# Modulated attention, Fourier mixing and product-key expert layer with final norm

A Trainium2 kernel in raw Bass, and a series of changes to it. Each change is traced through the code, then its result is given.

The kernel runs five engine programs in one block and orders them with explicit semaphores; PSUM is the one tensor `ps` of eight banks. Phase one builds the modulation, attention and Fourier mix; phase two scores the product keys, builds dense gates for the four sample blocks in `gbuf` and stores them to `gates_d`. The expert phase then goes through `NGRP` = 32 groups of `GRP` = 4 expert tiles: the tensor engine multiplies high and low parts, the scalar engine applies Gelu, and the vector engine multiplies by the gates and adds eight PSUM partial sums per group into `acc`. Block 0, the prompt, instead uses expert rows fetched by indirect DMA into `rowr`, summed in `acc0`. At the end each block of `XF` receives its residual and final norm, and the sync engine stores it to `y` as `s_y` counts up.

## The inputs

The reference program's inputs, by name, type and shape:

~~~text
x_prompt: float32 [1, 128, 1024]
x_sample: float32 [1, 512, 1024]
cache_k: float32 [1, 1, 128, 4, 128]
cache_v: float32 [1, 1, 128, 4, 128]
c: float32 [1, 1024]
c_ctx: float32 [1024]
w_mod: float32 [1, 1024, 6144]
b_mod: float32 [1, 6144]
norm1_g: float32 [1, 1024]
w_in: float32 [1, 1024, 2048]
lam_q1: float32 [1, 64]
lam_k1: float32 [1, 64]
lam_q2: float32 [1, 64]
lam_k2: float32 [1, 64]
subln_g: float32 [1, 128]
w_fourier: float32 [1, 4, 128, 128]
w_out: float32 [1, 1024, 1024]
norm2_g: float32 [1, 1024]
w_query: float32 [1, 1024, 2048]
sub_keys: float32 [1, 8, 2, 128, 128]
expert_u: float32 [1, 16384, 1024]
expert_v: float32 [1, 16384, 1024]
final_g: float32 [1024]
~~~

## The kernel

This version passes the check below. Parts that the changes do not touch are left out, as marked.

~~~python
import math
from contextlib import ExitStack
import numpy as np
import concourse.bass as bass
from concourse import mybir
ds = bass.ds
P = 128
D = 1024
KD = D // P
NBLK = 5
NSMP = 4
H = 4
DH = 64
NC = 512
MOD_CH = 12
IN_CH = 4
OUT_CH = 2
KEYS_S = 640
PH = 8
TOPK = 16
NKEY = 128
SLOTS = PH * TOPK
LAM_INIT = 0.8 - 0.6 * math.exp(-0.3 * 0)
EPS = 1e-6
NEG = -3.0e38
WRING = 3
NB1 = NKEY
GRP = 4
NGRP = NB1 // GRP
TS = NSMP * P
ROWS = 8
RR = 4
ORDER = (1, 2, 3, 4, 0)
QUAD = 4
QUADS = P // QUAD
PARTS = 8
PART = QUADS // PARTS
# ... lines 38 to 63 left out
    def query(b, g):
        return [(("query", b, g), "act"), (("score", b, g), "dve")]
# ... lines 66 to 74 left out
    def __init__(self, jobs, nbanks):
        self.pos = {name: n for n, (name, _) in enumerate(jobs)}
        self.who = [w for _, w in jobs]
        self.nbanks = nbanks
        self.total = len(jobs)
    def emptied(self, n):
        return self.who[n], sum(w == self.who[n] for w in self.who[:n + 1])
    def count(self, who):
        return sum(w == who for w in self.who)
def program(nc, xall, condT, w_mod, b_mod, norm1_g, w_in, lam4, subln_g, w_fourier, w_out, norm2_g,
# ... lines 85 to 87 left out
    ALU, ACT, AX = mybir.AluOpType, mybir.ActivationFunctionType, mybir.AxisListType
    B1, B2 = Banks(_phase1_jobs(), 8), Banks(_phase2_jobs(), 4)
    ctx = ExitStack()
    with ctx:
        def sb(name, shape, dt=f32):
            return ctx.enter_context(nc.sbuf_tensor(name, shape, dt))
        def sem(name):
            return ctx.enter_context(nc.semaphore(name))
# ... lines 96 to 115 left out
        ARENA = 51200
        arena = sb("arena", [P, WO])
        with nc.sbuf_tensor("arena_w", [P, ARENA - WO], f32) as arena_w:
            pass
        def cutout(lo, n, rows=slice(0, P)):
            return arena[rows, lo:lo + n] if lo < WO else arena_w[rows, lo - WO:lo - WO + n]
        X = cutout(XO, 5120).rearrange("p (b d) -> p b d", b=NBLK)
        F = cutout(XO, 2560).rearrange("p (b n) -> p b n", b=NBLK)
# ... lines 124 to 128 left out
        HT = cutout(BO, 5120).rearrange("p (k t) -> p k t", k=KD)
# ... lines 130 to 134 left out
        M = cutout(MO, 6144).rearrange("p (c w d) -> p c w d", c=2, w=3)
# ... lines 136 to 160 left out
        XF = cutout(MO, 5120).rearrange("p (b d) -> p b d", b=NBLK)
# ... lines 162 to 179 left out
        V = creg[:, 5632:8704].rearrange("p (b n) -> p b n", b=6)
# ... lines 181 to 188 left out
        wf = creg[:, 14848:15360].rearrange("p (g n) -> p g n", g=4)
        x1_d = nc.dram_tensor("x1_scratch", (NBLK * P, D), f32, kind="Internal").ap()
        gates_d = nc.dram_tensor("gates_scratch", (NB1, P, TS), f32, kind="Internal").ap()
        ps = ctx.enter_context(nc.psum_tensor("ps", [P, 8, NC], f32))
        s_x = sem("s_x"); s_cond = sem("s_cond"); s_const = sem("s_const"); s_bmod = sem("s_bmod")
        s_gbc = sem("s_gbc"); s_kc = sem("s_kc"); s_vc = sem("s_vc"); s_rope = sem("s_rope")
        s_dft = sem("s_dft"); s_wf = sem("s_wf"); s_wq = sem("s_wq"); s_keys = sem("s_keys"); s_fing = sem("s_fing")
        s_chunk = [sem(f"s_chunk{i}") for i in range(WRING)]
        s_chunk_used = sem("s_chunk_used")
        s_xr = [sem(f"s_xr{b}") for b in range(NBLK)]
        s_out = sem("s_out")
        s_set = sem("s_set"); s_exps = sem("s_exps"); s_sil = sem("s_sil")
        s_lamsum = sem("s_lamsum"); s_lamexp = sem("s_lamexp"); s_lam = sem("s_lam")
        s_fill1 = sem("s_fill1"); s_act1 = sem("s_act1"); s_dve1 = sem("s_dve1")
        s_rows = sem("s_rows"); s_bc = sem("s_bc")
        s_sq1 = sem("s_sq1"); s_var1 = sem("s_var1"); s_rstd1 = sem("s_rstd1"); s_h1 = sem("s_h1"); s_mod2 = sem("s_mod2")
        s_head = sem("s_head")
        s_scores = sem("s_scores"); s_amax = sem("s_amax"); s_exp = sem("s_exp"); s_w = sem("s_w")
        s_wT = sem("s_wT"); s_wTc = sem("s_wTc"); s_pv = sem("s_pv"); s_praw = sem("s_praw"); s_asq = sem("s_asq"); s_avar = sem("s_avar")
        s_arstd = sem("s_arstd"); s_att = sem("s_att"); s_attT = sem("s_attT"); s_mix = sem("s_mix")
        s_fill2 = sem("s_fill2"); s_act2 = sem("s_act2"); s_dve2 = sem("s_dve2")
        s_x1 = sem("s_x1"); s_sq2 = sem("s_sq2"); s_var2 = sem("s_var2"); s_rstd2 = sem("s_rstd2"); s_h2 = sem("s_h2")
        s_top = sem("s_top"); s_gexp = sem("s_gexp"); s_idx = sem("s_idx"); s_gate = sem("s_gate")
        s_staged = sem("s_staged"); s_ix = sem("s_ix")
        s_spill = sem("s_spill"); s_xf = sem("s_xf"); s_wq7 = sem("s_wq7")
        s_sel = sem("s_sel"); s_selT = sem("s_selT"); s_diff = sem("s_diff"); s_dsq = sem("s_dsq"); s_lhs1 = sem("s_lhs1"); s_rhs1 = sem("s_rhs1")
        s_gq = sem("s_gq"); s_gev = sem("s_gev"); s_gout = [sem(f"s_gout{i}") for i in range(2)]
        s_hThi = sem("s_hThi"); s_hTlo = sem("s_hTlo"); s_acc0 = sem("s_acc0")
        s_uin = [sem(f"s_uin{i}") for i in range(2)]
        s_vin = [sem(f"s_vin{i}") for i in range(2)]
        s_gin = [sem(f"s_gin{i}") for i in range(4)]
        s_uhi = sem("s_uhi"); s_ulo = sem("s_ulo"); s_vhi = sem("s_vhi"); s_vlo = sem("s_vlo")
        s_a = sem("s_a"); s_ge = sem("s_ge"); s_c = sem("s_c"); s_chi = sem("s_chi"); s_clo = sem("s_clo")
        s_vb = sem("s_vb"); s_flush = sem("s_flush")
        s_row = [sem(f"s_row{i}") for i in range(RR)]
        s_used = sem("s_used"); s_gelu = sem("s_gelu"); s_coef = sem("s_coef")
        s_x2 = sem("s_x2"); s_sq3 = sem("s_sq3"); s_var3 = sem("s_var3"); s_rstd3 = sem("s_rstd3"); s_y = sem("s_y")
        s_step = sem("s_step"); s_accfree = sem("s_accfree"); s_setp = sem("s_setp")
        DFT_C = MOD_CH + IN_CH
        OUT_C = DFT_C + 1
        CHUNKS = OUT_C + OUT_CH
        IN_ORDER = {"k": 0, "q": 1, "v": 2, "f": 3}
        IN_COL = {"q": 0, "k": 1, "v": 2, "f": 3}
        w_mod_v = w_mod.rearrange("(k p) n -> p k n", p=P)
        w_in_v = w_in.rearrange("(k p) n -> p k n", p=P)
        w_out_v = w_out.rearrange("(k p) n -> p k n", p=P)
        dftS = chunk[:, DFT_C % WRING].rearrange("p (m s) n -> p m s n", m=2)
        w_query_v = w_query.rearrange("(k p) n -> p k n", p=P)
        UNITS = [(b, h) for b in range(NBLK) for h in range(H)]
        def seq(u):
            return 1 if u[0] else 0
        block = ctx.enter_context(nc.Block())
        @block.sync
        def _(sp):
            for i in range(CHUNKS):
                if i == 1:
                    sp.dma_start(X, xall.rearrange("(b p) d -> p b d", p=P)).then_inc(s_x, 16)
# ... lines 246 to 258 left out
                if i == DFT_C - 1:
                    sp.wait_ge(s_h1, NBLK)
                    sp.dma_start(dftC, dft_ch_d).then_inc(s_dft, 16)
                    sp.dma_start(wf, w_fourier).then_inc(s_dft, 16)
            sp.wait_ge(s_wT, len(UNITS))
            for b in range(NBLK):
                sp.dma_start(X[:, b], xall[b * P:(b + 1) * P, :]).then_inc(s_xr[b], 16)
            sp.wait_ge(s_mix, NBLK)
            sp.wait_ge(s_out, 32)
            sp.dma_start(wq, w_query_v[:, 0:7, :]).then_inc(s_wq, 16)
            sp.dma_start(wq7, w_query_v[:, 7, :]).then_inc(s_wq7, 16)
            sp.dma_start(keys, keysT).then_inc(s_keys, 16)
            for b in range(NBLK):
                sp.wait_ge(s_x1, 2 * (b + 1))
                sp.dma_start(x1_d[b * P:(b + 1) * P, :], X[:, b]).then_inc(s_spill, 16)
            def load_u(n, r):
                sp.dma_start(U_in[:, r], expert_uT[ds(n, 1)].rearrange("a p k n -> (a p) k n") if not isinstance(n, int)
                             else expert_uT[n]).then_inc(s_uin[r], 16)
            def load_v(n, r):
                sp.dma_start(V_in[:, r], expert_v[ds(n * P, P), :] if not isinstance(n, int)
                             else expert_v[n * P:(n + 1) * P, :]).then_inc(s_vin[r], 16)
            def load_gates(n, j):
                sp.dma_start(gate_in[:, j], gates_d[ds(n, 1)].rearrange("a p t -> (a p) t") if not isinstance(n, int)
                             else gates_d[n]).then_inc(s_gin[j], 16)
            for b in range(1, NBLK):
                for half in range(2):
                    if b == NBLK - 1 and half:
                        sp.wait_ge(s_fill2, B2.total)
                        for j in range(2):
                            load_u(j, j)
                    sp.wait_ge(s_gev, QUADS * (b - 1) + QUADS // 2 * (half + 1))
                    t0 = half * (P // 2)
                    sp.dma_start(gates_d[:, :, (b - 1) * P + t0:(b - 1) * P + t0 + P // 2].rearrange("i p t -> p i t"),
                                 gbuf[:, :, t0:t0 + P // 2]).then_inc(s_gout[half], 16)
            for half in range(2):
                sp.wait_ge(s_gout[half], 16 * NSMP)
            for j in range(2):
                load_v(j, j)
                load_gates(j, j)
            for j in range(2, GRP):
                sp.wait_ge(s_ulo, j - 1)
                load_u(j, j % 2)
                sp.wait_ge(s_vlo, j - 1)
                load_v(j, j % 2)
                load_gates(j, j)
            with sp.Fori(1, NGRP) as i:
                for j in range(GRP):
                    n = i * GRP + j
                    sp.wait_ge(s_ulo, n - 1)
                    load_u(n, j % 2)
                    sp.wait_ge(s_vlo, n - 1)
                    load_v(n, j % 2)
                    sp.wait_ge(s_c, n - 3)
                    load_gates(n, j)
            sp.dma_start(fing, final_g.unsqueeze(0).broadcast_to([P, D])).then_inc(s_fing, 16)
            sp.wait_ge(s_hTlo, 1)
            sp.dma_start(XF, x1_d.rearrange("(b p) d -> p b d", p=P)).then_inc(s_xf, 16)
            for b in range(NBLK):
                sp.wait_ge(s_y, b + 1)
                sp.dma_start(y[b * P:(b + 1) * P, :], XF[:, b]).then_inc(s_out, 16)
            sp.wait_ge(s_out, 16 * (NBLK + 2))
        @block.gpsimd
        def _(pool):
            pool.iota(iota[:, :], pattern=[[1, NKEY]], base=0, channel_multiplier=0,
                      allow_small_or_imprecise_dtypes=True).then_inc(s_setp, 1)
            pool.memset(powe[:, :], -0.5).then_inc(s_setp, 1)
            pool.wait_ge(s_setp, 2)
            def spread_mod(j):
                pool.wait_ge(s_rows, j + 1)
                part, half = j // 2, j % 2
                cols = slice(half * NC, (half + 1) * NC)
                for c in range(2):
                    if part < 2:
                        dst = M1[:, c, 1 - part, cols]
                    else:
                        dst = G2[:, c, cols] if part == 5 else M[:, c, {2: G1, 3: SH2, 4: SC2}[part], cols]
                    pool.partition_broadcast(dst, rows[32 * c:32 * c + 1, j % 2, :], P).then_inc(s_bc, 1)
            for j in range(4):
                spread_mod(j)
            pool.wait_ge(s_bc, 8)
            pool.wait_ge(s_var1, 1)
            pool.tensor_tensor(rstd[:, :], ss[:, :], powe[:, 0:NBLK], ALU.pow).then_inc(s_rstd1, 1)
            pool.wait_ge(s_rstd1, 1)
            for j in range(4, MOD_CH):
                spread_mod(j)
            pool.wait_ge(s_bc, 2 * MOD_CH)
            for b in range(NBLK):
                pool.wait_ge(s_avar, b + 1)
                pool.tensor_tensor(ss4[:, 1, :], ss4[:, 0, :], powe[:, 0:H], ALU.pow).then_inc(s_arstd, 1)
            for b in range(NBLK):
                pool.wait_ge(s_var2, b + 1)
                pool.tensor_tensor(rstd[:, b:b + 1], ss[:, b:b + 1], powe[:, 0:1], ALU.pow).then_inc(s_rstd2, 1)
            for b in range(1, NBLK):
                pool.wait_ge(s_selT, b)
                for p in range(QUADS):
                    q = (b - 1) * QUADS + p
                    if q >= LR:
                        pool.wait_ge(s_gq, q - LR + 1)
                    pool.tensor_tensor(lhs1[q % LR], iota[:, :].unsqueeze(1).broadcast_to([P, QUAD, NKEY]),
                                       selT[:, b % 2, 1, p * QUAD:(p + 1) * QUAD].unsqueeze(2).broadcast_to([P, QUAD, NKEY]),
                                       ALU.subtract).then_inc(s_diff, 1)
            def fetch(table, i, t, first, base):
                st = i * (ROWS // 2) + t
                if not first:
                    pool.wait_ge(s_used, 2 * st - 2)
                at = (i - base) * ROWS + 2 * t
                src = idx[:, ds(at, 2)] if not isinstance(i, int) else idx[:, at:at + 2]
                pool.tensor_copy(idxn[:, t % 2, :], src).then_inc(s_ix, 1)
                pool.wait_ge(s_ix, st + 1)
                pool.sem_inc(s_staged, 1)
                for r in range(2):
                    row = 2 * (t % 2) + r
                    pool.indirect_dma_start(
                        out=rowr[:, row, :], out_offset=None, in_=table,
                        in_offset=bass.IndirectOffsetOnAxis(ap=idxn[:, t % 2, r:r + 1], axis=0)
                    ).then_inc(s_row[row], 16)
            pool.wait_ge(s_idx, 1)
            pool.wait_ge(s_fill2, B2.total)
            for t in range(ROWS // 2):
                fetch(expert_u, 0, t, t < 2, 0)
            with pool.Fori(1, NGRP // 2) as i:
                for t in range(ROWS // 2):
                    fetch(expert_u, i, t, False, 0)
            with pool.Fori(NGRP // 2, NGRP) as i:
                for t in range(ROWS // 2):
                    fetch(expert_v, i, t, False, NGRP // 2)
            for b in range(NBLK):
                pool.wait_ge(s_var3, b + 1)
                pool.tensor_tensor(rstd[:, b:b + 1], ss[:, b:b + 1], powe[:, 0:1], ALU.pow).then_inc(s_rstd3, 1)
        @block.scalar
        def _(act):
            act.dma_start(cond[:, :, :], condT).then_inc(s_cond, 16)
            act.dma_start(bmod, b_mod).then_inc(s_bmod, 16)
            act.dma_start(ident[:, :], ident_d).then_inc(s_const, 16)
            act.dma_start(lamv[:, :, :], lam4.unsqueeze(0).broadcast_to([P, 4, DH])).then_inc(s_const, 16)
            act.dma_start(gsub[:, :], subln_g.unsqueeze(1)).then_inc(s_const, 16)
            act.dma_start(gbc[:, 0, :], norm1_g.unsqueeze(0).broadcast_to([P, D])).then_inc(s_gbc, 16)
            act.dma_start(gbc[:, 1, :], norm2_g.unsqueeze(0).broadcast_to([P, D])).then_inc(s_gbc, 16)
            act.dma_start(ktc, cache_k).then_inc(s_kc, 16)
            n = {"act": 0}
            def emptied1():
                return s_act1
            act.wait_ge(s_cond, 16)
            act.wait_ge(s_set, 1)
            act.activation(sil[:, :, 0:2], cond[:, :, :], ACT.Exp, scale=-1.0).then_inc(s_exps, 1)
            act.wait_ge(s_lamsum, 1)
            act.activation(lam[:, 2:4], lam[:, 0:2], ACT.Exp).then_inc(s_lamexp, 1)
            act.wait_ge(s_x, 16)
            for b in range(NBLK):
                if b:
                    act.wait_ge(s_sq1, b)
                act.activation(junk, X[:, b], ACT.Square, accum_out=ss[:, b:b + 1]).then_inc(s_sq1, 1)
            def bank1(*name):
                i = B1.pos[name]
                act.wait_ge(s_fill1, i + 1)
                return ps[:, i % 8, :]
            for j in range(MOD_CH):
# ... lines 416 to 419 left out
                act.wait_ge(s_rows, j + 1)
                act.nop().then_inc(s_act1, 1)
            def heads_out(name, dst):
                act.activation(dst, bank1(*name).rearrange("p (h t) -> p h t", h=H), ACT.Copy,
                               scale=DH ** -0.5 if name[1] == "q" else 1.0).then_inc(s_act1, 1)
            act.wait_ge(s_mod2, 1)
            act.wait_ge(s_h1, NBLK)
# ... lines 427 to 460 left out
            def mix_out(u):
                s, g = u
                src = bank1("fmix", s, g)
                if s == 0:
                    act.copy(mixT[:, 4 + g, 0:P], src[:, 0:P]).then_inc(s_act1, 1)
                else:
                    act.copy(mixT[:, 4 + g, P:NBLK * P], src).then_inc(s_act1, 1)
# ... lines 468 to 474 left out
            def keys_of(b):
                return P if b == 0 else KEYS_S // 2
# ... lines 477 to 487 left out
            def weights_out(i):
                b, h = UNITS[i]
                act.wait_ge(s_wT, i + 1)
                if i >= 2:
                    act.wait_ge(s_pv, i - 1)
                if b == 0:
                    act.copy(WtT[:, i % 2, 0, :], ps[:, 4, 0:P]).then_inc(s_wTc, 1)
                else:
                    act.copy(WtT[:, i % 2, 0:4, :], ps[:, 4, :].rearrange("p (s n) -> p s n", s=4))
                    act.copy(WtT[:, i % 2, 4, :], ps[:, 5, 0:P]).then_inc(s_wTc, 1)
# ... lines 498 to 507 left out
            def att_out(b):
                act.wait_ge(s_attT, b + 1)
                act.activation(mixT[:, 0:4, b * P:(b + 1) * P], ps[:, 7, :].rearrange("p (h t) -> p h t", h=H),
                               ACT.Copy, scale=lam[:, 7:8]).then_inc(s_mix, 1)
# ... lines 512 to 525 left out
            def bank2(*name):
                i = B2.pos[name]
                act.wait_ge(s_fill2, i + 1)
                return ps[:, i % 4, :]
# ... lines 530 to 534 left out
            def one_hot(q):
                act.wait_ge(s_diff, q + 1)
                act.activation(lhs1[q % LR], lhs1[q % LR], ACT.Square).then_inc(s_dsq, 1)
                act.wait_ge(s_dsq, q + 1)
                act.activation(lhs1[q % LR], lhs1[q % LR], ACT.Relu, bias=1.0, scale=-1.0).then_inc(s_lhs1, 1)
            def dense_gates(b, part):
                for p in range(part * PART, (part + 1) * PART):
                    q = (b - 1) * QUADS + p
                    act.wait_ge(s_gq, q + 1)
                    act.copy(gbuf[:, :, p * QUAD:(p + 1) * QUAD],
                             ps[:, 4 + q % 4, :].rearrange("p (t n) -> p n t", t=QUAD)).then_inc(s_gev, 1)
                    if p + LR - 1 < QUADS:
                        one_hot(q + LR - 1)
            def query_out(b, g):
                act.copy(qTq, bank2("query", b, g).rearrange("p (g t) -> p g t", g=4)).then_inc(s_act2, 1)
            def sel_out(b):
                act.copy(selT[:, b % 2], bank2("selT", b)[:, 0:3 * P].rearrange("p (w t) -> p w t", w=3)).then_inc(s_act2, 1)
                act.wait_ge(s_act2, B2.emptied(B2.pos[("selT", b)])[1])
                act.nop().then_inc(s_selT, 1)
                for p in range(LR - 1):
                    one_hot((b - 1) * QUADS + p)
            act.wait_ge(s_spill, 16 * NBLK)
            query_out(ORDER[0], 0)
            query_out(ORDER[0], 1)
            for n, b in enumerate(ORDER):
                if n:
                    sel_out(n)
                ahead = [(b, 2), (b, 3)] + ([(ORDER[n + 1], 0), (ORDER[n + 1], 1)] if n + 1 < NBLK else [])
                for part in range(PARTS):
                    if part % 2 and part // 2 < len(ahead):
                        query_out(*ahead[part // 2])
                    if part == PARTS - 3 and n + 1 == NBLK:
                        act.wait_ge(s_fill2, B2.total)
                        act.copy(hT_hi[:, :, :], h2T[:, :, P:]).then_inc(s_hThi, 1)
                    if part == PARTS - 2:
                        act.wait_ge(s_top, n + 1)
                        act.activation(top[:, :, :], top[:, :, :], ACT.Exp).then_inc(s_gexp, 1)
                    if n >= 2 and part in (0, PARTS // 2):
                        act.wait_ge(s_gout[2 * part // PARTS], 16 * (n - 1))
                    if n:
                        dense_gates(n, part)
            def split_u(n, r, k, first):
                act.wait_ge(s_uin[r], k)
                if not first:
                    act.wait_ge(s_a, n - 1)
                act.copy(U_hi[:, r], U_in[:, r]).then_inc(s_uhi, 1)
            def experts(i, first, last):
                for j in range(GRP):
                    n = i * GRP + j
                    if not (last and j == GRP - 1):
                        split_u(n + 1, (j + 1) % 2, 16 * (i * 2 + (j + 1) // 2 + 1), first and j == 0)
                    act.wait_ge(s_vin[j % 2], 16 * (i * 2 + j // 2 + 1))
                    if not first:
                        act.wait_ge(s_vb, 8 * i)
                    act.copy(V_hi[:, j], V_in[:, j % 2]).then_inc(s_vhi, 1)
                    act.wait_ge(s_a, n + 1)
                    if not (first and j < 2):
                        act.wait_ge(s_clo, n - 1)
                    act.activation(act_t[:, j % 2], ps[:, j % 2, :], ACT.Gelu).then_inc(s_ge, 1)
                    act.wait_ge(s_c, n + 1)
                    act.copy(C_hi[:, j], act_t[:, j % 2]).then_inc(s_chi, 1)
            split_u(0, 0, 16, True)
            experts(0, True, False)
            with act.Fori(1, NGRP // 2) as i:
                experts(i, False, False)
            act.wait_ge(s_used, SLOTS)
            act.activation(dots[:, :], dots[:, :], ACT.Gelu).then_inc(s_gelu, 1)
            with act.Fori(NGRP // 2, NGRP - 1) as i:
                experts(i, False, False)
            experts(NGRP - 1, False, True)
            for b in range(NBLK):
                act.wait_ge(s_x2, b + 1)
                act.activation(acc0 if b == 0 else acc[:, b - 1], XF[:, b], ACT.Square, accum_out=ss[:, b:b + 1]).then_inc(s_sq3, 1)
        @block.vector
        def _(dve):
            steps = [0]
            def link(ins):
                steps[0] += 1
                ins.then_inc(s_step, 1)
                dve.wait_ge(s_step, steps[0])
            link(dve.memset(sil[:, :, :], 0.0))
            dve.memset(ones[:, :], 1.0).then_inc(s_set, 1)
            dve.wait_ge(s_exps, 1)
            link(dve.tensor_scalar(sil[:, :, 0:2], sil[:, :, 0:2], 1.0, None, ALU.add))
            link(dve.reciprocal(sil[:, :, 0:2], sil[:, :, 0:2]))
            link(dve.tensor_tensor(cond[:, :, :], cond[:, :, :], sil[:, :, 0:2], ALU.mult))
            link(dve.memset(sil[:, :, 0:2], 0.0))
            link(dve.tensor_copy(sil[:, :, 0:1], cond[:, :, 0:1]))
            dve.tensor_copy(sil[:, :, 32:33], cond[:, :, 1:2]).then_inc(s_sil, 1)
            dve.wait_ge(s_const, 48)
            link(dve.tensor_tensor(lamv[:, 0:2, :], lamv[:, 0:2, :], lamv[:, 2:4, :], ALU.mult))
            dve.tensor_reduce(lam[:, 0:2], lamv[:, 0:2, :], AX.X, ALU.add).then_inc(s_lamsum, 1)
            dve.wait_ge(s_lamexp, 1)
            link(dve.tensor_tensor(lam[:, 4:5], lam[:, 3:4], lam[:, 2:3], ALU.subtract))
            link(dve.tensor_scalar(lam[:, 5:6], lam[:, 4:5], -LAM_INIT, None, ALU.add))
            dve.tensor_scalar(lam[:, 7:8], gsub[:, :], 1.0 - LAM_INIT, None, ALU.mult).then_inc(s_lam, 1)
            dve.wait_ge(s_sq1, NBLK)
            dve.tensor_scalar(ss[:, :], ss[:, :], 1.0 / D, EPS, ALU.mult, ALU.add).then_inc(s_var1, 1)
            dve.wait_ge(s_bc, 8)
            dve.wait_ge(s_gbc, 32)
# ... lines 635 to 638 left out
            for b in range(NBLK):
                c = min(b, 1)
                link(dve.scalar_tensor_tensor(out=H1[:, b], in0=X[:, b], scalar=rstd[:, b:b + 1],
                                              in1=M1[:, c, 0, :], op0=ALU.mult, op1=ALU.mult))
                dve.tensor_tensor(H1[:, b], H1[:, b], M1[:, c, 1, :], ALU.add).then_inc(s_h1, 1)
            dve.wait_ge(s_bc, 2 * MOD_CH)
            for c in range(2):
# ... lines 646 to 648 left out
            def bank1(*name):
                i = B1.pos[name]
                dve.wait_ge(s_fill1, i + 1)
                return ps[:, i % 8, :]
            def rope(c, b, count):
# ... lines 654 to 656 left out
                elif c == "q":
                    dve.wait_ge(s_fill1, B1.pos[("headT", "k", 3)] + 1)
                if count:
                    dve.wait_ge(s_dve1, count)
                out = heads[:, b % 2, :]
                zg = z.rearrange("p (g e) -> p g e", g=8)
                zs = z.rearrange("p (g w e) -> p g w e", g=16, w=2)
                t0 = ropet[:, 0, :].rearrange("p (g e) -> p g e", g=8)
                t1 = ropet[:, 1, :].rearrange("p (g u w e) -> p g u w e", g=8, u=2, w=2)
                zu = z.rearrange("p (g u w e) -> p g u w e", g=8, u=2, w=2)
                cos = ropec[:, 0, b - 1, :].unsqueeze(1).broadcast_to([P, 8, DH])
                sin = ropec[:, 1, b - 1, :].rearrange("p (u w e) -> p u w e", u=2, w=2)
                dve.tensor_tensor(t0, zg, cos, ALU.mult)
# ... lines 670 to 672 left out
                steps[0] += 1
                ins.then_inc(s_step, 1)
                dve.wait_ge(s_step, steps[0])
                dve.tensor_tensor(out, ropet[:, 0, :], ropet[:, 1, :], ALU.add).then_inc(s_dve1, 1)
            dve.wait_ge(s_rope, 32)
            count = 0
# ... lines 679 to 693 left out
            def neg_max(i):
                b, h = UNITS[i]
                z_, n_ = (1, P) if b == 0 else (2, KEYS_S // 2)
                for m in range(2):
                    dve.wait_ge(s_scores, 2 * i + m + 1)
                    if i >= 2:
                        dve.wait_ge(s_exp, 2 * (i - 2) + m + 1)
                    dve.tensor_reduce(amax[:, i % 2, m:m + 1], ps[:, 2 * m:2 * m + z_, 0:n_], AX.XY, ALU.max,
                                      negate=True).then_inc(s_amax, 1)
# ... lines 703 to 713 left out
            def att_var(b):
                dve.wait_ge(s_asq, b + 1)
                dve.tensor_scalar(ss4[:, 0, :], ss4[:, 0, :], 1.0 / P, EPS, ALU.mult, ALU.add).then_inc(s_avar, 1)
            def att_norm(b):
                dve.wait_ge(s_arstd, b + 1)
                a = att.rearrange("p (h e) -> p h e", h=H)
                dve.tensor_tensor(a, a, ss4[:, 1, :].unsqueeze(2).broadcast_to([P, H, P]), ALU.mult).then_inc(s_att, 1)
# ... lines 721 to 730 left out
            def bank2(*name):
                i = B2.pos[name]
                dve.wait_ge(s_fill2, i + 1)
                return ps[:, i % 4, :]
            def make_h2(b):
                c = min(b, 1)
                dve.wait_ge(s_sq2, b + 1)
                dve.tensor_scalar(ss[:, b:b + 1], ss[:, b:b + 1], 1.0 / D, EPS, ALU.mult, ALU.add).then_inc(s_var2, 1)
                dve.wait_ge(s_rstd2, b + 1)
                link(dve.scalar_tensor_tensor(out=H2[b], in0=X[:, b], scalar=rstd[:, b:b + 1],
                                              in1=M[:, c, SC2, :], op0=ALU.mult, op1=ALU.mult))
                dve.tensor_tensor(H2[b], H2[b], M[:, c, SH2, :], ALU.add).then_inc(s_h2, 1)
# ... lines 743 to 754 left out
            def note(ins):
                steps[0] += 1
                ins.then_inc(s_step, 1)
                return steps[0]
# ... lines 759 to 821 left out
            def gate_weights(n):
                b = ORDER[n]
                dve.wait_ge(s_gexp, n + 1)
                link(dve.tensor_reduce(gsum[:, 0, :], top[:, :, :], AX.X, ALU.add))
                link(dve.reciprocal(gsum[:, 0, :], gsum[:, 0, :]))
                dve.tensor_tensor(gates[:, min(b, 1), :].rearrange("p (h j) -> p h j", h=PH), top[:, :, :],
                                  gsum[:, 0, :].unsqueeze(2).broadcast_to([P, PH, TOPK]), ALU.mult).then_inc(s_gate, 1)
# ... lines 829 to 842 left out
            for n, b in enumerate(ORDER):
                for g in range(4):
# ... lines 845 to 849 left out
                    if n and g:
                        gate_rows(n, 2 * g - 1)
                dve.wait_ge(s_step, steps[0])
                select(n)
                if n:
# ... lines 855 to 860 left out
                gate_weights(n)
            def split_u(n, r, first):
                dve.wait_ge(s_uhi, n + 1)
                dve.tensor_tensor(U_lo[:, r], U_in[:, r], U_hi[:, r].bitcast(f32), ALU.subtract).then_inc(s_ulo, 1)
            def experts(i, first, last, prompt_row):
                for j in range(GRP):
                    n = i * GRP + j
                    if not (last and j == GRP - 1):
                        split_u(n + 1, (j + 1) % 2, False)
                    dve.wait_ge(s_vhi, n + 1)
                    dve.tensor_tensor(V_lo[:, j], V_in[:, j % 2], V_hi[:, j].bitcast(f32), ALU.subtract).then_inc(s_vlo, 1)
                    dve.wait_ge(s_gin[j], 16 * (i + 1))
                    dve.wait_ge(s_ge, n + 1)
                    dve.tensor_tensor(act_t[:, j % 2], act_t[:, j % 2], gate_in[:, j], ALU.mult).then_inc(s_c, 1)
                    dve.wait_ge(s_chi, n + 1)
                    dve.tensor_tensor(C_lo[:, j], act_t[:, j % 2], C_hi[:, j].bitcast(f32), ALU.subtract).then_inc(s_clo, 1)
                for q in range(8):
                    prompt_row(i, q)
                    dve.wait_ge(s_vb, 8 * i + q + 1)
                    part = acc[:, q // 2, (q % 2) * NC:(q % 2 + 1) * NC]
                    dve.tensor_tensor(part, part, ps[:, 4 + q % 4, :], ALU.add).then_inc(s_flush, 1)
            def dot_row(i, q):
                r = q % RR
                dve.wait_ge(s_row[r], 16 * (2 * i + q // RR + 1))
                at = i * ROWS + q
                dst = dots[:, at:at + 1] if isinstance(at, int) else dots[:, ds(at, 1)]
                dve.scalar_tensor_tensor(out=rowr[:, r, :], in0=rowr[:, r, :], scalar=1.0, in1=H2[0],
                                         op0=ALU.mult, op1=ALU.mult, accum_out=dst).then_inc(s_used, 1)
            def add_row(i, q):
                r = q % RR
                dve.wait_ge(s_row[r], 16 * (2 * i + q // RR + 1))
                dve.wait_ge(s_used, i * ROWS + q)
                at = (i - NGRP // 2) * ROWS + q
                c = coef[:, at:at + 1] if isinstance(at, int) else coef[:, ds(at, 1)]
                dve.scalar_tensor_tensor(out=acc0, in0=rowr[:, r, :], scalar=c, in1=acc0,
                                         op0=ALU.mult, op1=ALU.add).then_inc(s_used, 1)
            split_u(0, 0, True)
            dve.wait_ge(s_gate, NBLK)
            dve.wait_ge(s_gq, QUADS * NSMP)
            dve.memset(cutout(XO, 5120), 0.0).then_inc(s_acc0, 1)
            dve.wait_ge(s_acc0, 1)
            experts(0, True, False, dot_row)
            with dve.Fori(1, NGRP // 2) as i:
                experts(i, False, False, dot_row)
            dve.wait_ge(s_gelu, 1)
            dve.tensor_tensor(coef[:, :], dots[:, :], gates[:, 0, :], ALU.mult).then_inc(s_coef, 1)
            dve.wait_ge(s_coef, 1)
            with dve.Fori(NGRP // 2, NGRP - 1) as i:
                experts(i, False, False, add_row)
            experts(NGRP - 1, False, True, add_row)
            dve.wait_ge(s_xf, 16)
            dve.wait_ge(s_flush, 8 * NGRP)
            dve.wait_ge(s_used, 2 * SLOTS)
            for b in range(NBLK):
                a = acc0 if b == 0 else acc[:, b - 1]
                link(dve.tensor_tensor(a, a, G2[:, min(b, 1), :], ALU.mult))
                dve.tensor_tensor(XF[:, b], XF[:, b], a, ALU.add).then_inc(s_x2, 1)
            dve.wait_ge(s_fing, 16)
            for b in range(NBLK):
                dve.wait_ge(s_sq3, b + 1)
                dve.tensor_scalar(ss[:, b:b + 1], ss[:, b:b + 1], 1.0 / D, EPS, ALU.mult, ALU.add).then_inc(s_var3, 1)
                dve.wait_ge(s_rstd3, b + 1)
                dve.scalar_tensor_tensor(out=XF[:, b], in0=XF[:, b], scalar=rstd[:, b:b + 1], in1=fing,
                                         op0=ALU.mult, op1=ALU.mult).then_inc(s_y, 1)
        @block.tensor
        def _(pe):
            def bank1(*name):
                i = B1.pos[name]
                if i >= 8:
                    who, n = B1.emptied(i - 8)
                    pe.wait_ge(s_act1 if who == "act" else s_dve1, n)
                return ps[:, i % 8, :]
            def chunk_ready(i):
                pe.wait_ge(s_chunk[i % WRING], 16 * (i // WRING + 1))
# ... lines 935 to 937 left out
            for j in range(MOD_CH):
# ... lines 939 to 943 left out
                nc.tensor.matmul(out[0:33, :], ones[:, :], bmod[:, j * NC:(j + 1) * NC], start=False,
                                 stop=True).then_inc(s_fill1, 1)
            pe.wait_ge(s_const, 48)
            pe.wait_ge(s_kc, 16)
            out = bank1("keyT", "cache")
# ... lines 949 to 972 left out
            def headT(c, b):
                out = bank1("headT", c, b)
                who, n = B1.emptied(B1.pos[("z", c, b)])
                pe.wait_ge(s_act1 if who == "act" else s_dve1, n)
                for h in range(H):
                    last = nc.tensor.transpose(out[:, h * P:(h + 1) * P], heads[:, b % 2, h * P:(h + 1) * P], ident[:, :])
                last.then_inc(s_fill1, 1)
# ... lines 980 to 1004 left out
            def fourier_ch(u):
                s, g = u
                i = units.index(u)
                w = NC if s else P
                out = bank1("fmix", s, g)
                pe.wait_ge(s_act1, B1.emptied(B1.pos[("fcos", s, g)])[1])
                pe.wait_ge(s_dve1, B1.emptied(B1.pos[("fsin", s, g)])[1])
                nc.tensor.matmul(out[:, 0:w], fold[:, 0, g, :], fstage[:, i % 2, 0, 0:w], start=True, stop=False)
                nc.tensor.matmul(out[:, 0:w], fold[:, 1, g, :], fstage[:, i % 2, 1, 0:w], start=False, stop=True).then_inc(s_fill1, 1)
# ... lines 1014 to 1039 left out
            def key_blocks(b):
                return 1 if b == 0 else 5
            def weightsT(i):
                pe.wait_ge(s_w, i + 1)
                if i:
                    pe.wait_ge(s_wTc, i)
                for s in range(key_blocks(UNITS[i][0])):
                    last = nc.tensor.transpose(ps[:, 4 + s // 4, (s % 4) * P:(s % 4) * P + P],
                                               Wt[:, i % 2, s * P:(s + 1) * P], ident[:, :])
                last.then_inc(s_wT, 1)
# ... lines 1050 to 1060 left out
            def attT(b):
                pe.wait_ge(s_att, b + 1)
                if b:
                    pe.wait_ge(s_mix, b)
                for h in range(H):
                    last = nc.tensor.transpose(ps[:, 7, h * P:(h + 1) * P], att[:, h * P:(h + 1) * P], ident[:, :])
                last.then_inc(s_attT, 1)
# ... lines 1068 to 1077 left out
            def bank2(*name):
                i = B2.pos[name]
                if i >= 4:
                    who, n = B2.emptied(i - 4)
                    pe.wait_ge(s_act2 if who == "act" else s_dve2, n)
                return ps[:, i % 4, :]
# ... lines 1084 to 1119 left out
            def selT_fill(b):
                pe.wait_ge(s_gate, b)
                out = bank2("selT", b)
                for w, src in enumerate((sel[:, 0, :], sel[:, 1, :], gates[:, 1, :])):
                    last = nc.tensor.transpose(out[:, w * P:(w + 1) * P], src, ident[:, :])
                last.then_inc(s_fill2, 1)
            def dense_gates(b, part):
                for p in range(part * PART, (part + 1) * PART):
                    q = (b - 1) * QUADS + p
                    pe.wait_ge(s_lhs1, q + 1)
                    pe.wait_ge(s_rhs1, q + 1)
                    if q >= 4:
                        pe.wait_ge(s_gev, q - 3)
                    for t in range(QUAD):
                        last = nc.tensor.matmul(ps[:, 4 + q % 4, t * P:(t + 1) * P], lhs1[q % LR][:, t, :],
                                                rhs1[q % RR1][:, t, :], start=True, stop=True)
                    last.then_inc(s_gq, 1)
            pe.wait_ge(s_wq, 16)
            pe.wait_ge(s_wq7, 16)
            pe.wait_ge(s_keys, 16)
            pe.wait_ge(s_act2, B2.emptied(B2.pos[("h2T", NBLK - 1, 1)])[1])
            for g in range(2):
                query(ORDER[0], g, 0)
                query(ORDER[0], g, 1)
            for n, b in enumerate(ORDER):
# ... lines 1145 to 1149 left out
                for part in range(PARTS):
                    if part < len(ahead):
                        query(*ahead[part])
                    if n:
                        dense_gates(n, part)
            def products3(out, hi, lo, rhi, rlo, start, stop):
                nc.tensor.matmul(out, hi, rhi, start=start, stop=False)
                nc.tensor.matmul(out, hi, rlo, start=False, stop=False)
                return nc.tensor.matmul(out, lo, rhi, start=False, stop=stop)
            def experts(i, first):
                for j in range(GRP):
                    n = i * GRP + j
                    pe.wait_ge(s_ulo, n + 1)
                    if not (first and j < 2):
                        pe.wait_ge(s_ge, n - 1)
                    for k in range(KD):
                        last = products3(ps[:, j % 2, :], U_hi[:, j % 2, k, :], U_lo[:, j % 2, k, :],
                                         hT_hi[:, k, :], hT_lo[:, k, :], k == 0, k == KD - 1)
                    last.then_inc(s_a, 1)
                for q in range(8):
                    if not (first and q < 4):
                        pe.wait_ge(s_flush, 8 * i + q - 3)
                    for j in range(GRP):
                        if q == 0:
                            pe.wait_ge(s_clo, i * GRP + j + 1)
                            pe.wait_ge(s_vlo, i * GRP + j + 1)
                        tok = slice((q // 2) * P, (q // 2 + 1) * P)
                        col = slice((q % 2) * NC, (q % 2 + 1) * NC)
                        last = products3(ps[:, 4 + q % 4, :], C_hi[:, j, tok], C_lo[:, j, tok],
                                         V_hi[:, j, col], V_lo[:, j, col], j == 0, j == GRP - 1)
                    last.then_inc(s_vb, 1)
            pe.wait_ge(s_hTlo, 1)
            pe.wait_ge(s_act2, B2.count("act"))
            pe.wait_ge(s_dve2, B2.count("dve"))
            pe.wait_ge(s_gev, QUADS * NSMP)
            experts(0, True)
            with pe.Fori(1, NGRP) as i:
# ... lines 1187 to 1198 left out
    def dft(n):
        a = 2 * np.pi * ((np.arange(n)[:, None] * np.arange(n)[None, :]) % n) / n
        return np.cos(a) / np.sqrt(n), np.sin(a) / np.sqrt(n)
# ... lines 1202 to 1206 left out
def kernel(**inputs):
# ... lines 1208 to 1227 left out
    args = [nc.dram_tensor(f"in_{k}", v.shape, f32, kind="ExternalInput").ap() for k, v in arrays.items()]
    outs = {"y": (NBLK * P, D), "state_k": (P, NC), "state_v": (P, NC)}
    args += [nc.dram_tensor(f"out_{k}", s, f32, kind="ExternalOutput").ap() for k, s in outs.items()]
# ... lines 1231 to 1236 left out
~~~

## The check

Each version is built for the chip and then run in the instruction-level simulator with its race detector on. The run must end, and the outputs must be finite and agree with the reference within bounds. A version can fail by a data race (a PSUM bank conflict among them), a semaphore race, a deadlock, NaN or inf, wrong values, a read of memory that it has not written, or a refusal by the build. The simulator fills memory that was never written with NaN and refuses most reads of bytes that still belong to an earlier tile.

## Change 1, to the kernel above

This one passes the check and is taken as given; some later changes start from it.

~~~diff
--- before.py
+++ after.py
@@ -192,7 +192,7 @@
         ps = ctx.enter_context(nc.psum_tensor("ps", [P, 8, NC], f32))
         s_x = sem("s_x"); s_cond = sem("s_cond"); s_const = sem("s_const"); s_bmod = sem("s_bmod")
         s_gbc = sem("s_gbc"); s_kc = sem("s_kc"); s_vc = sem("s_vc"); s_rope = sem("s_rope")
-        s_dft = sem("s_dft"); s_wf = sem("s_wf"); s_wq = sem("s_wq"); s_keys = sem("s_keys"); s_fing = sem("s_fing")
+        s_dft = sem("s_dft"); s_wq = sem("s_wq"); s_keys = sem("s_keys"); s_fing = sem("s_fing")
         s_chunk = [sem(f"s_chunk{i}") for i in range(WRING)]
         s_chunk_used = sem("s_chunk_used")
         s_xr = [sem(f"s_xr{b}") for b in range(NBLK)]
@@ -202,7 +202,6 @@
         s_fill1 = sem("s_fill1"); s_act1 = sem("s_act1"); s_dve1 = sem("s_dve1")
         s_rows = sem("s_rows"); s_bc = sem("s_bc")
         s_sq1 = sem("s_sq1"); s_var1 = sem("s_var1"); s_rstd1 = sem("s_rstd1"); s_h1 = sem("s_h1"); s_mod2 = sem("s_mod2")
-        s_head = sem("s_head")
         s_scores = sem("s_scores"); s_amax = sem("s_amax"); s_exp = sem("s_exp"); s_w = sem("s_w")
         s_wT = sem("s_wT"); s_wTc = sem("s_wTc"); s_pv = sem("s_pv"); s_praw = sem("s_praw"); s_asq = sem("s_asq"); s_avar = sem("s_avar")
         s_arstd = sem("s_arstd"); s_att = sem("s_att"); s_attT = sem("s_attT"); s_mix = sem("s_mix")
@@ -211,7 +210,7 @@
         s_top = sem("s_top"); s_gexp = sem("s_gexp"); s_idx = sem("s_idx"); s_gate = sem("s_gate")
         s_staged = sem("s_staged"); s_ix = sem("s_ix")
         s_spill = sem("s_spill"); s_xf = sem("s_xf"); s_wq7 = sem("s_wq7")
-        s_sel = sem("s_sel"); s_selT = sem("s_selT"); s_diff = sem("s_diff"); s_dsq = sem("s_dsq"); s_lhs1 = sem("s_lhs1"); s_rhs1 = sem("s_rhs1")
+        s_selT = sem("s_selT"); s_diff = sem("s_diff"); s_dsq = sem("s_dsq"); s_lhs1 = sem("s_lhs1"); s_rhs1 = sem("s_rhs1")
         s_gq = sem("s_gq"); s_gev = sem("s_gev"); s_gout = [sem(f"s_gout{i}") for i in range(2)]
         s_hThi = sem("s_hThi"); s_hTlo = sem("s_hTlo"); s_acc0 = sem("s_acc0")
         s_uin = [sem(f"s_uin{i}") for i in range(2)]
@@ -223,7 +222,7 @@
         s_row = [sem(f"s_row{i}") for i in range(RR)]
         s_used = sem("s_used"); s_gelu = sem("s_gelu"); s_coef = sem("s_coef")
         s_x2 = sem("s_x2"); s_sq3 = sem("s_sq3"); s_var3 = sem("s_var3"); s_rstd3 = sem("s_rstd3"); s_y = sem("s_y")
-        s_step = sem("s_step"); s_accfree = sem("s_accfree"); s_setp = sem("s_setp")
+        s_step = sem("s_step"); s_setp = sem("s_setp")
         DFT_C = MOD_CH + IN_CH
         OUT_C = DFT_C + 1
         CHUNKS = OUT_C + OUT_CH
@@ -235,8 +234,6 @@
         dftS = chunk[:, DFT_C % WRING].rearrange("p (m s) n -> p m s n", m=2)
         w_query_v = w_query.rearrange("(k p) n -> p k n", p=P)
         UNITS = [(b, h) for b in range(NBLK) for h in range(H)]
-        def seq(u):
-            return 1 if u[0] else 0
         block = ctx.enter_context(nc.Block())
         @block.sync
         def _(sp):
@@ -395,9 +392,6 @@
             act.dma_start(gbc[:, 0, :], norm1_g.unsqueeze(0).broadcast_to([P, D])).then_inc(s_gbc, 16)
             act.dma_start(gbc[:, 1, :], norm2_g.unsqueeze(0).broadcast_to([P, D])).then_inc(s_gbc, 16)
             act.dma_start(ktc, cache_k).then_inc(s_kc, 16)
-            n = {"act": 0}
-            def emptied1():
-                return s_act1
             act.wait_ge(s_cond, 16)
             act.wait_ge(s_set, 1)
             act.activation(sil[:, :, 0:2], cond[:, :, :], ACT.Exp, scale=-1.0).then_inc(s_exps, 1)
@@ -660,7 +654,6 @@
                     dve.wait_ge(s_dve1, count)
                 out = heads[:, b % 2, :]
                 zg = z.rearrange("p (g e) -> p g e", g=8)
-                zs = z.rearrange("p (g w e) -> p g w e", g=16, w=2)
                 t0 = ropet[:, 0, :].rearrange("p (g e) -> p g e", g=8)
                 t1 = ropet[:, 1, :].rearrange("p (g u w e) -> p g u w e", g=8, u=2, w=2)
                 zu = z.rearrange("p (g u w e) -> p g u w e", g=8, u=2, w=2)
~~~

## Change 2, on top of change 1

~~~diff
--- before.py
+++ after.py
@@ -310,8 +310,8 @@
             sp.dma_start(fing, final_g.unsqueeze(0).broadcast_to([P, D])).then_inc(s_fing, 16)
             sp.wait_ge(s_hTlo, 1)
             sp.dma_start(XF, x1_d.rearrange("(b p) d -> p b d", p=P)).then_inc(s_xf, 16)
-            for b in range(NBLK):
-                sp.wait_ge(s_y, b + 1)
+            for n, b in enumerate(ORDER):
+                sp.wait_ge(s_y, n + 1)
                 sp.dma_start(y[b * P:(b + 1) * P, :], XF[:, b]).then_inc(s_out, 16)
             sp.wait_ge(s_out, 16 * (NBLK + 2))
         @block.gpsimd
@@ -379,8 +379,8 @@
             with pool.Fori(NGRP // 2, NGRP) as i:
                 for t in range(ROWS // 2):
                     fetch(expert_v, i, t, False, NGRP // 2)
-            for b in range(NBLK):
-                pool.wait_ge(s_var3, b + 1)
+            for n, b in enumerate(ORDER):
+                pool.wait_ge(s_var3, n + 1)
                 pool.tensor_tensor(rstd[:, b:b + 1], ss[:, b:b + 1], powe[:, 0:1], ALU.pow).then_inc(s_rstd3, 1)
         @block.scalar
         def _(act):
@@ -596,8 +596,8 @@
             with act.Fori(NGRP // 2, NGRP - 1) as i:
                 experts(i, False, False)
             experts(NGRP - 1, False, True)
-            for b in range(NBLK):
-                act.wait_ge(s_x2, b + 1)
+            for n, b in enumerate(ORDER):
+                act.wait_ge(s_x2, n + 1)
                 act.activation(acc0 if b == 0 else acc[:, b - 1], XF[:, b], ACT.Square, accum_out=ss[:, b:b + 1]).then_inc(s_sq3, 1)
         @block.vector
         def _(dve):
@@ -872,6 +872,10 @@
                     dve.wait_ge(s_vb, 8 * i + q + 1)
                     part = acc[:, q // 2, (q % 2) * NC:(q % 2 + 1) * NC]
                     dve.tensor_tensor(part, part, ps[:, 4 + q % 4, :], ALU.add).then_inc(s_flush, 1)
+                    if last and q % 2:
+                        residual(q // 2)
+                        if q > 1:
+                            norm3(q // 2 - 1)
             def dot_row(i, q):
                 r = q % RR
                 dve.wait_ge(s_row[r], 16 * (2 * i + q // RR + 1))
@@ -887,6 +891,26 @@
                 c = coef[:, at:at + 1] if isinstance(at, int) else coef[:, ds(at, 1)]
                 dve.scalar_tensor_tensor(out=acc0, in0=rowr[:, r, :], scalar=c, in1=acc0,
                                          op0=ALU.mult, op1=ALU.add).then_inc(s_used, 1)
+            def residual(n):
+                b = ORDER[n]
+                if n == 0:
+                    dve.wait_ge(s_xf, 16)
+                if b:
+                    dve.wait_ge(s_flush, 8 * (NGRP - 1) + 2 * b)
+                else:
+                    dve.wait_ge(s_used, 2 * SLOTS)
+                a = acc0 if b == 0 else acc[:, b - 1]
+                link(dve.tensor_tensor(a, a, G2[:, min(b, 1), :], ALU.mult))
+                dve.tensor_tensor(XF[:, b], XF[:, b], a, ALU.add).then_inc(s_x2, 1)
+            def norm3(n):
+                b = ORDER[n]
+                if n == 0:
+                    dve.wait_ge(s_fing, 16)
+                dve.wait_ge(s_sq3, n + 1)
+                dve.tensor_scalar(ss[:, b:b + 1], ss[:, b:b + 1], 1.0 / D, EPS, ALU.mult, ALU.add).then_inc(s_var3, 1)
+                dve.wait_ge(s_rstd3, n + 1)
+                dve.scalar_tensor_tensor(out=XF[:, b], in0=XF[:, b], scalar=rstd[:, b:b + 1], in1=fing,
+                                         op0=ALU.mult, op1=ALU.mult).then_inc(s_y, 1)
             split_u(0, 0, True)
             dve.wait_ge(s_gate, NBLK)
             dve.wait_ge(s_gq, QUADS * NSMP)
~~~

The change puts the final phase in `ORDER` on four engines and calls new functions `residual` and `norm3` inside the last group's flush loop. Two things are to be checked: whether every block's `acc` and `XF` pass through the residual and final norm exactly once in the whole vector program, and whether each count of `s_x2`, `s_sq3`, `s_var3`, `s_rstd3` and `s_y` names the same block on every engine.

`experts(NGRP - 1, False, True, add_row)` reaches the new branch at `q` = 1, 3, 5 and 7. There `residual(0)` to `residual(3)` treat blocks 1 to 4, and `norm3(0)` to `norm3(2)` treat blocks 1 to 3. The diff keeps the lines after that call, whose two loops `for b in range(NBLK)` treat all five blocks. Blocks 1 to 4 get the residual twice, and blocks 1 to 3 the norm twice.

`norm3(0)` raises `s_y` to 1, and the sync engine starts the store that reads `XF[:, 1]`. Its completion shows only in `s_out`. From there to the old residual loop the vector engine waits on `s_row`, `s_used`, `s_vb`, `s_flush`, `s_step`, `s_sq3`, `s_rstd3` and `s_xf`, none of which the store raises. The old loop's pass `b` = 1 then writes `XF[:, 1]` under an unfinished read.

The counts also part: the fourth `s_var3` and `s_y` belong to the old loop's block 0, while the other engines take them for block 4. Those lines follow the residual loop, so the overwrite is met first.

Verdict: it fails with a data race.

Result: the version failed with a data race.

~~~text
RaceCondition: Single-core race (core 0)
WRITE(arena) without proper synchronization with prior op READ(arena) that updates s_out to 48, but this WRITE only waited on s_out >= 32. The prior op is SDMA packets on HWDGE queue of SP (qSPDynamicHW) engines 0,1,2,3,4,5,6,7,8,9,10,11,12,13,14,15 (#429 on engine 0).
Prior Instruction I-252 :  SP DMACopy wait:S[s_y]>=1 out=[dt.float32@out_y_set+131072:[[1024, 128], [1, 1024]]] in=[dt.float32@arena_set+8192:[[18432, 128], [1, 1024]]] queue=qSPDynamicHW mode=Copy oob_is_err=True cce_op=AluOpType.bypass single_packet=False ant_dge_precooked=True  update:S[s_out]+=16
[cut]
~~~

## Change 3, to the kernel above

~~~diff
--- before.py
+++ after.py
@@ -212,7 +212,7 @@
         s_staged = sem("s_staged"); s_ix = sem("s_ix")
         s_spill = sem("s_spill"); s_xf = sem("s_xf"); s_wq7 = sem("s_wq7")
         s_sel = sem("s_sel"); s_selT = sem("s_selT"); s_diff = sem("s_diff"); s_dsq = sem("s_dsq"); s_lhs1 = sem("s_lhs1"); s_rhs1 = sem("s_rhs1")
-        s_gq = sem("s_gq"); s_gev = sem("s_gev"); s_gout = [sem(f"s_gout{i}") for i in range(2)]
+        s_gq = sem("s_gq"); s_gev = sem("s_gev"); s_gout = sem("s_gout")
         s_hThi = sem("s_hThi"); s_hTlo = sem("s_hTlo"); s_acc0 = sem("s_acc0")
         s_uin = [sem(f"s_uin{i}") for i in range(2)]
         s_vin = [sem(f"s_vin{i}") for i in range(2)]
@@ -289,9 +289,8 @@
                     sp.wait_ge(s_gev, QUADS * (b - 1) + QUADS // 2 * (half + 1))
                     t0 = half * (P // 2)
                     sp.dma_start(gates_d[:, :, (b - 1) * P + t0:(b - 1) * P + t0 + P // 2].rearrange("i p t -> p i t"),
-                                 gbuf[:, :, t0:t0 + P // 2]).then_inc(s_gout[half], 16)
-            for half in range(2):
-                sp.wait_ge(s_gout[half], 16 * NSMP)
+                                 gbuf[:, :, t0:t0 + P // 2]).then_inc(s_gout, 16)
+            sp.wait_ge(s_gout, 32 * NSMP)
             for j in range(2):
                 load_v(j, j)
                 load_gates(j, j)
@@ -570,7 +569,7 @@
                         act.wait_ge(s_top, n + 1)
                         act.activation(top[:, :, :], top[:, :, :], ACT.Exp).then_inc(s_gexp, 1)
                     if n >= 2 and part in (0, PARTS // 2):
-                        act.wait_ge(s_gout[2 * part // PARTS], 16 * (n - 1))
+                        act.wait_ge(s_gout, 16 * (2 * (n - 2) + (1 if part == 0 else 2)))
                     if n:
                         dense_gates(n, part)
             def split_u(n, r, k, first):
~~~

The change replaces the two `s_gout` semaphores, one per half of `gbuf`, with a single semaphore that all gate stores increment. Two things are to be checked: whether `s_gout` at `32 * NSMP` means that all stores to `gates_d` have landed before `load_gates`, and whether each count the scalar engine awaits means that the store of the half it overwrites has finished reading `gbuf`.

Four blocks (`NSMP` = 4) with two halves give 8 stores of 16 increments, 128 in all. The sync engine waits for `32 * NSMP` = 128 before `load_gates`, which needs every increment of every store, so all of `gates_d` has landed there.

For `n` = 1 the scalar engine makes `PARTS * PART` = 32 copies into `gbuf`. The sync engine issues the first half's store at `s_gev` 16 and the second's at 32. Between the two it waits on `s_gev` alone, so both can be in flight when the scalar engine reaches `n` = 2, `part` = 0 and waits for 16.

The Trainium skill's page "DMA: Bandwidth & Descriptors" says that a DMA over 128 partitions runs on 16 engines, each posting one increment independently. Eight engines done with both stores and eight done with neither also make 16. The wait then passes, and `dense_gates(2, 0)` overwrites `gbuf` columns that the first store has still to read. A chip is exposed to this as well.

Verdict: it fails with a semaphore race.

Result: the version failed with a semaphore race.

~~~text
SemaphoreRace: Activation (I-1532) waits for semaphore $179 s_gout >= 16, which can be met by SP (I-113) (incremented it to 16) and also by SP (I-115) (incremented it to 32): on hardware the wait may pass after either.
~~~

## Change 4, on top of change 1

~~~diff
--- before.py
+++ after.py
@@ -379,8 +379,8 @@
             with pool.Fori(NGRP // 2, NGRP) as i:
                 for t in range(ROWS // 2):
                     fetch(expert_v, i, t, False, NGRP // 2)
-            for b in range(NBLK):
-                pool.wait_ge(s_var3, b + 1)
+            for n, b in enumerate(ORDER):
+                pool.wait_ge(s_var3, n + 1)
                 pool.tensor_tensor(rstd[:, b:b + 1], ss[:, b:b + 1], powe[:, 0:1], ALU.pow).then_inc(s_rstd3, 1)
         @block.scalar
         def _(act):
@@ -596,8 +596,8 @@
             with act.Fori(NGRP // 2, NGRP - 1) as i:
                 experts(i, False, False)
             experts(NGRP - 1, False, True)
-            for b in range(NBLK):
-                act.wait_ge(s_x2, b + 1)
+            for n, b in enumerate(ORDER):
+                act.wait_ge(s_x2, n + 1)
                 act.activation(acc0 if b == 0 else acc[:, b - 1], XF[:, b], ACT.Square, accum_out=ss[:, b:b + 1]).then_inc(s_sq3, 1)
         @block.vector
         def _(dve):
@@ -872,6 +872,10 @@
                     dve.wait_ge(s_vb, 8 * i + q + 1)
                     part = acc[:, q // 2, (q % 2) * NC:(q % 2 + 1) * NC]
                     dve.tensor_tensor(part, part, ps[:, 4 + q % 4, :], ALU.add).then_inc(s_flush, 1)
+                    if last and q % 2:
+                        residual(q // 2)
+                        if q > 1:
+                            norm3(q // 2 - 1)
             def dot_row(i, q):
                 r = q % RR
                 dve.wait_ge(s_row[r], 16 * (2 * i + q // RR + 1))
@@ -887,6 +891,26 @@
                 c = coef[:, at:at + 1] if isinstance(at, int) else coef[:, ds(at, 1)]
                 dve.scalar_tensor_tensor(out=acc0, in0=rowr[:, r, :], scalar=c, in1=acc0,
                                          op0=ALU.mult, op1=ALU.add).then_inc(s_used, 1)
+            def residual(n):
+                b = ORDER[n]
+                if n == 0:
+                    dve.wait_ge(s_xf, 16)
+                if b:
+                    dve.wait_ge(s_flush, 8 * (NGRP - 1) + 2 * b)
+                else:
+                    dve.wait_ge(s_used, 2 * SLOTS)
+                a = acc0 if b == 0 else acc[:, b - 1]
+                link(dve.tensor_tensor(a, a, G2[:, min(b, 1), :], ALU.mult))
+                dve.tensor_tensor(XF[:, b], XF[:, b], a, ALU.add).then_inc(s_x2, 1)
+            def norm3(n):
+                b = ORDER[n]
+                if n == 0:
+                    dve.wait_ge(s_fing, 16)
+                dve.wait_ge(s_sq3, n + 1)
+                dve.tensor_scalar(ss[:, b:b + 1], ss[:, b:b + 1], 1.0 / D, EPS, ALU.mult, ALU.add).then_inc(s_var3, 1)
+                dve.wait_ge(s_rstd3, n + 1)
+                dve.scalar_tensor_tensor(out=XF[:, b], in0=XF[:, b], scalar=rstd[:, b:b + 1], in1=fing,
+                                         op0=ALU.mult, op1=ALU.mult).then_inc(s_y, 1)
             split_u(0, 0, True)
             dve.wait_ge(s_gate, NBLK)
             dve.wait_ge(s_gq, QUADS * NSMP)
@@ -901,20 +925,9 @@
             with dve.Fori(NGRP // 2, NGRP - 1) as i:
                 experts(i, False, False, add_row)
             experts(NGRP - 1, False, True, add_row)
-            dve.wait_ge(s_xf, 16)
-            dve.wait_ge(s_flush, 8 * NGRP)
-            dve.wait_ge(s_used, 2 * SLOTS)
-            for b in range(NBLK):
-                a = acc0 if b == 0 else acc[:, b - 1]
-                link(dve.tensor_tensor(a, a, G2[:, min(b, 1), :], ALU.mult))
-                dve.tensor_tensor(XF[:, b], XF[:, b], a, ALU.add).then_inc(s_x2, 1)
-            dve.wait_ge(s_fing, 16)
-            for b in range(NBLK):
-                dve.wait_ge(s_sq3, b + 1)
-                dve.tensor_scalar(ss[:, b:b + 1], ss[:, b:b + 1], 1.0 / D, EPS, ALU.mult, ALU.add).then_inc(s_var3, 1)
-                dve.wait_ge(s_rstd3, b + 1)
-                dve.scalar_tensor_tensor(out=XF[:, b], in0=XF[:, b], scalar=rstd[:, b:b + 1], in1=fing,
-                                         op0=ALU.mult, op1=ALU.mult).then_inc(s_y, 1)
+            residual(NBLK - 1)
+            norm3(NBLK - 2)
+            norm3(NBLK - 1)
         @block.tensor
         def _(pe):
             def bank1(*name):
@@ -1159,18 +1172,20 @@
                         last = products3(ps[:, j % 2, :], U_hi[:, j % 2, k, :], U_lo[:, j % 2, k, :],
                                          hT_hi[:, k, :], hT_lo[:, k, :], k == 0, k == KD - 1)
                     last.then_inc(s_a, 1)
-                for q in range(8):
-                    if not (first and q < 4):
+                order = [(q, j) for q in range(2) for j in range(GRP - 1)] + [(q, GRP - 1) for q in range(2)]
+                order += [(q, j) for q in range(2, 8) for j in range(GRP)]
+                for q, j in order:
+                    if j == 0 and not (first and q < 4):
                         pe.wait_ge(s_flush, 8 * i + q - 3)
-                    for j in range(GRP):
-                        if q == 0:
-                            pe.wait_ge(s_clo, i * GRP + j + 1)
-                            pe.wait_ge(s_vlo, i * GRP + j + 1)
-                        tok = slice((q // 2) * P, (q // 2 + 1) * P)
-                        col = slice((q % 2) * NC, (q % 2 + 1) * NC)
-                        last = products3(ps[:, 4 + q % 4, :], C_hi[:, j, tok], C_lo[:, j, tok],
-                                         V_hi[:, j, col], V_lo[:, j, col], j == 0, j == GRP - 1)
-                    last.then_inc(s_vb, 1)
+                    if q == 0:
+                        pe.wait_ge(s_clo, i * GRP + j + 1)
+                        pe.wait_ge(s_vlo, i * GRP + j + 1)
+                    tok = slice((q // 2) * P, (q // 2 + 1) * P)
+                    col = slice((q % 2) * NC, (q % 2 + 1) * NC)
+                    last = products3(ps[:, 4 + q % 4, :], C_hi[:, j, tok], C_lo[:, j, tok],
+                                     V_hi[:, j, col], V_lo[:, j, col], j == 0, j == GRP - 1)
+                    if j == GRP - 1:
+                        last.then_inc(s_vb, 1)
             pe.wait_ge(s_hTlo, 1)
             pe.wait_ge(s_act2, B2.count("act"))
             pe.wait_ge(s_dve2, B2.count("dve"))
~~~

The change moves the residual and final norm into `residual` and `norm3`, run in `ORDER` partly inside the last flush loop, and interleaves the tensor engine's first two output accumulations. Two things are to be checked: whether each `s_y` count awaited by the sync engine means that the `XF[:, b]` it stores is normalised, and whether the interleaved sums in `ps` keep their `s_flush`, `s_clo` and `s_vlo` ordering.

`norm3` follows `ORDER` = (1, 2, 3, 4, 0), so counts 1 to 5 of `s_y` stand for blocks 1, 2, 3, 4, 0. The sync engine keeps `for b in range(NBLK)` with `sp.wait_ge(s_y, b + 1)`. Counts 2 to 5 release blocks 1 to 4, each normalised one count earlier, but count 1 releases `XF[:, 0]`.

That count comes at `q` = 3 of the last group. Block 0's add waits for `residual(NBLK - 1)`, after the flush loop, behind `s_used` and the `s_step` of `link`. The store raises neither; its end shows only in `s_out`. The add therefore writes `XF[:, 0]` under an unfinished read, and what is sent to `y` lacks the final norm.

On the tensor engine the sums `q` = 0 and 1 lie in separate banks, `ps[:, 4]` and `ps[:, 5]`. Each waits for `s_flush` at `j == 0` except in group 0, where the banks hold no earlier partial sum to flush, and every `(0, j)` precedes `(1, j)`, so the `s_clo` and `s_vlo` waits cover both. That place holds; the store of block 0 does not.

Verdict: it fails with a data race.

Result: the version failed with a data race.

~~~text
RaceCondition: Single-core race (core 0)
WRITE(arena) without proper synchronization with prior op READ(arena) that updates s_out to 48, but this WRITE only waited on s_out >= 32. The prior op is SDMA packets on HWDGE queue of SP (qSPDynamicHW) engines 0,1,2,3,4,5,6,7,8,9,10,11,12,13,14,15 (#429 on engine 0).
Prior Instruction I-252 :  SP DMACopy wait:S[s_y]>=1 out=[dt.float32@out_y_set:[[1024, 128], [1, 1024]]] in=[dt.float32@arena_set+7168:[[18432, 128], [1, 1024]]] queue=qSPDynamicHW mode=Copy oob_is_err=True cce_op=AluOpType.bypass single_packet=False ant_dge_precooked=True  update:S[s_out]+=16
[cut]
~~~
